# A change to a kernel

A Trainium2 kernel in Tile. Each change is traced through the code before it is run; then its result is given, and at the end why.

## The inputs

From the reference program:

~~~python
D_MODEL = 1024
BATCH = 1
SEQ = 1024
DEPTH = 2
HEAD_DIM = 64
N_HEADS_A = D_MODEL // (2 * HEAD_DIM)
N_HEADS_B = D_MODEL // (2 * HEAD_DIM)
N_HEADS_C = D_MODEL // (2 * HEAD_DIM)
A_WIDTH = N_HEADS_A * HEAD_DIM
B_WIDTH = N_HEADS_B * HEAD_DIM
HYB_IN = 3 * A_WIDTH + 3 * B_WIDTH + N_HEADS_B
DIFF_QK = 2 * N_HEADS_C * HEAD_DIM
DIFF_V = N_HEADS_C * 2 * HEAD_DIM
D_FF = 2816
CONV_WIDTH = 3
ROPE_THETA = 10000.0
DILATED_PATTERNS = ((128, 1), (512, 4), (2048, 16))
BLOCK_Q = 128
NORM_EPS = 1e-6
SUBLN_EPS = 1e-5
N_EVEN = (DEPTH + 1) // 2
N_ODD = DEPTH // 2
kernel_name = "hybrid_dilated_fox_diffattn_convglu"
_drawn_inputs = setup_inputs
def setup_inputs(seed: int = 0) -> dict:
    key = jax.random.key(seed)
    ks = jax.random.split(key, 20)
    nrm = lambda k, shape, fan_in: jax.random.normal(k, shape, jnp.float32) * fan_in ** -0.5
    return {
        "x": jax.random.normal(ks[0], (BATCH, SEQ, D_MODEL), jnp.float32),
        "attn_norm": 1.0 + 0.02 * jax.random.normal(ks[1], (DEPTH, D_MODEL), jnp.float32),
        "ffn_norm": 1.0 + 0.02 * jax.random.normal(ks[2], (DEPTH, D_MODEL), jnp.float32),
        "final_norm": 1.0 + 0.02 * jax.random.normal(ks[3], (D_MODEL,), jnp.float32),
        "hyb_w_in": nrm(ks[4], (N_EVEN, D_MODEL, HYB_IN), D_MODEL),
        "hyb_b_f": 2.0 + 0.5 * jax.random.normal(ks[5], (N_EVEN, N_HEADS_B), jnp.float32),
        "hyb_w_out": nrm(ks[6], (N_EVEN, A_WIDTH + B_WIDTH, D_MODEL), A_WIDTH + B_WIDTH),
        "diff_w_qkv": nrm(ks[7], (N_ODD, D_MODEL, 2 * DIFF_QK + DIFF_V), D_MODEL),
        "diff_lambda": 0.1 * jax.random.normal(ks[8], (N_ODD, 4, HEAD_DIM), jnp.float32),
        "diff_subln": 1.0 + 0.02 * jax.random.normal(ks[9], (N_ODD, 2 * HEAD_DIM), jnp.float32),
        "diff_w_out": nrm(ks[10], (N_ODD, DIFF_V, D_MODEL), DIFF_V),
        "ffn_w_up": nrm(ks[11], (DEPTH, D_MODEL, 2 * D_FF), D_MODEL),
        "ffn_conv_w": nrm(ks[12], (DEPTH, CONV_WIDTH, D_FF), CONV_WIDTH),
        "ffn_conv_b": 0.01 * jax.random.normal(ks[13], (DEPTH, D_FF), jnp.float32),
        "ffn_w_down": nrm(ks[14], (DEPTH, D_FF, D_MODEL), D_FF),
    }
def setup_inputs(seed=0):
    import zlib
    import numpy as np
    out = dict(_drawn_inputs(seed))
    spreads = {}
    factors = {'final_norm': 9.043, 'diff_subln': 13.402, 'ffn_conv_b': 7.332}
    for name, (base, spread) in spreads.items():
        noise = np.random.default_rng([zlib.crc32(name.encode()), seed]).standard_normal(out[name].shape)
        drawn = base * np.exp(spread * noise) if base else spread * noise
        out[name] = __import__('jax').numpy.asarray(drawn.astype(out[name].dtype))
    for name, factor in factors.items():
        out[name] = (out[name] * factor).astype(out[name].dtype)
    return out
~~~

## The kernel

This version passes the check below. Parts that the changes do not touch are left out, as marked.

~~~python
import math
from contextlib import ExitStack
import numpy as np
import concourse.bass as bass
import concourse.tile as tile
from concourse import mybir
from concourse._compat import with_exitstack
F32 = mybir.dt.float32
F32R = mybir.dt.float32r
BF16 = mybir.dt.bfloat16
AF = mybir.ActivationFunctionType
ALU = mybir.AluOpType
AX = mybir.AxisListType
PSUM = bass.MemoryType.PSUM
DRAM = bass.MemoryType.DRAM
P = 128
T = 1024
D = 1024
NK = D // P
HT = 512
NF = 22
DFF = 2816
EPS = 1e-6
SUBEPS = 1e-5
BIG = 3.0e38
NEG = -1.0e30
LAM_INIT = 0.8 - 0.6 * math.exp(-0.3 * 1)
PC = 528
def f(ap):
    return ap.bitcast(F32)
def drain(gen):
# ... lines 32 to 39 stand in the diff
        self.npj = 0
        self.wq, self.wt, self.wnext, self.wstop = [], {}, 0, 1 << 30
    def setup(self):
        nc, tc, a = self.nc, self.tc, self.a
        E = self.ctx.enter_context
        self.cp = E(tc.tile_pool(name="cp", bufs=1))
        self.big = E(tc.tile_pool(name="big", bufs=32))
        self.wp = E(tc.tile_pool(name="wp", bufs=5))
        self.dr = E(tc.tile_pool(name="dr", bufs=1, space=DRAM))
        self.banks = {"A": 2, "B": 1, "O": 1}
        pool = E(tc.tile_pool(name="ps", bufs=1, space=PSUM))
        self.pools = {t: pool for t in self.banks}
        trunk = self
        class Psum:
            @staticmethod
            def tile(shape, dt, name, tag):
                ring = trunk.pmap.get(tag, [tag])
                k = trunk.pcnt.get(tag, 0)
                trunk.pcnt[tag] = k + 1
                bank = ring[k % len(ring)]
                return trunk.pools[bank].tile(shape, dt, name=name, tag=bank, bufs=trunk.banks[bank])
        self.psp = Psum
        self.gn = self.cp.tile([P, 40], F32, name="gn")
        nc.sync.dma_start(self.gn, a["gn"])
        self.ones = self.cp.tile([P, P], F32, name="ones")
        nc.gpsimd.memset(self.ones, 1.0)
    def setup2(self):
        nc, a, cp, ap = self.nc, self.a, self.cp, self.ap
        t1, t2 = (ap.tile([P, T], F32, name="e", tag="e", bufs=self.ebufs)[:, :HT] for _ in range(2))
        self.ident = cp.tile([P, P], F32, name="ident")
        self.put(self.ident, a["ident"])
# ... lines 71 to 73 left out
        self.put(t1[:, :P], a["mqk"])
        nc.vector.tensor_copy(self.mqk, t1[:, :P])
        self.subg = cp.tile([P, 1], F32, name="subg")
        self.put(self.subg, a["subg"])
        lt, lp, ls = t2[:, :256], t2[:, 256:384].rearrange("p (a d) -> p a d", a=2), t2[:, 384:386]
        self.put(lt, a["lam"].broadcast_to([P, 256]))
# ... lines 80 to 85 left out
        nc.vector.tensor_scalar(self.nlam, self.nlam, -LAM_INIT, None, ALU.add)
        nc.vector.tensor_scalar(self.subg, self.subg, 1.0 - LAM_INIT, None, ALU.mult)
    def wadd(self, src, n):
        self.wq.append((src, n))
# ... lines 90 to 92 left out
    def wadd_made(self, make):
        self.wq.append((make, HT))
        return len(self.wq) - 1
    def wget(self, i, ahead=4):
        nc = self.nc
        while self.wnext <= min(i + ahead, len(self.wq) - 1, self.wstop):
# ... lines 99 to 120 left out
    def mm3(self, ps, wh, wl, nh, nl, first, last, **kw):
        mm = self.mm
        mm(ps, wh, nh, start=first, stop=False, **kw)
        mm(ps, wh, nl, start=False, stop=False, **kw)
        mm(ps, wl, nh, start=False, stop=last, **kw)
    def mm3v(self, ps, nh, nl, wh, wl, first, last):
        mm = self.mm
        mm(ps, nh, wh, start=first, stop=False)
        mm(ps, nh, wl, start=False, stop=False)
        mm(ps, nl, wh, start=False, stop=last)
    def split(self, hi, lo, src, scale=None):
        nc = self.nc
        if scale is None:
            nc.scalar.activation(hi, src, AF.Copy)
            nc.vector.tensor_tensor(lo, src, f(hi), ALU.subtract)
        else:
            nc.scalar.activation(hi, src, AF.Copy, scale=scale)
            nc.vector.scalar_tensor_tensor(lo, src, scale, f(hi), ALU.mult, ALU.subtract)
    def rsqrt_cols(self, pool, src, w, scale, eps, out=None):
# ... lines 140 to 143 left out
        if isinstance(eps, float):
            nc.vector.tensor_scalar(x, src, scale, eps, ALU.mult, ALU.add)
        else:
            nc.vector.scalar_tensor_tensor(x, src, scale, eps, ALU.mult, ALU.add)
# ... lines 148 to 151 left out
        nc.vector.tensor_scalar(z, z, -0.5, 1.5, ALU.mult, ALU.add)
# ... lines 153 to 157 left out
    def put(self, dst, src):
        self.nc.sync.dma_start(dst, src)
    def store(self, dst, src):
        self.nc.gpsimd.dma_start(dst, src)
    def cols_to_dram(self, pool, cols, w, row):
# ... lines 163 to 167 left out
        self.put(row.rearrange("o (b q) -> (o b) q", q=P), s[:w])
# ... lines 169 to 180 left out
    def norm_a(self, st, c, half, src, gi):
        nc = self.nc
        if gi is not None:
            g = self.gn[:, gi * 8 + c:gi * 8 + c + 1]
            st["h"][c, half] = self.big.tile([P, HT], F32R, name="nh", tag="big")
# ... lines 186 to 193 left out
    def norm_b(self, st, c, half, src, gi, sq):
        nc = self.nc
        if gi is not None:
            g = self.gn[:, gi * 8 + c:gi * 8 + c + 1]
            st["l"][c, half] = self.big.tile([P, HT], F32R, name="nl", tag="big")
            nc.vector.scalar_tensor_tensor(st["l"][c, half], src, g, f(st["h"][c, half]),
                                           ALU.mult, ALU.subtract)
        if c:
            nc.vector.tensor_tensor(st["acc"][half], st["acc"][half], sq, ALU.add)
    def norm_chunk(self, st, c, half, src, gi):
        self.norm_b(st, c, half, src, gi, self.norm_a(st, c, half, src, gi))
# ... lines 205 to 227 left out
    def g_mm(self, ps, idx, n, half, ks=range(NK)):
        for k in ks:
# ... lines 230 to 232 left out
    def out_heads(self, o, half, k):
        if k not in self.odirect:
            self.split_out(o, half, None, self.od[0][k], self.od[1][k], 0)
            return
        self.O[k, half] = (self.big.tile([P, HT], F32R, name="oh_", tag="big"),
                           self.big.tile([P, HT], F32R, name="ol_", tag="big"))
        self.split(*self.O[k, half], o)
    def split_out(self, o, half, scale, dst_h, dst_l, r):
# ... lines 241 to 243 left out
        self.split(hi, lo, o, scale)
        c = slice(half * HT, (half + 1) * HT)
        self.store(dst_h[r:r + P, c], f(hi))
        self.store(dst_l[r:r + P, c], f(lo))
# ... lines 248 to 255 left out
    def rope_b(self, ab, x2, half, scale, dst, r):
        nc, ap = self.nc, self.ap
        c = slice(half * HT, (half + 1) * HT)
        ts = []
        for tab in (self.tabs[1], self.tabs[0]):
            t = ap.tile([P, HT], F32, name="rt2", tag="rt2", bufs=2)
            nc.vector.tensor_tensor(t, x2, tab[:, c], ALU.mult)
            ts.append(t)
        for d, op in ((0, ALU.subtract), (1, ALU.add)):
            nc.vector.tensor_tensor(ab[d], ab[d], ts[d], op)
# ... lines 266 to 271 left out
    def job_rope(self, s1, s2, n, scale, dst, r):
        w1, w2 = self.wadd8(s1), self.wadd8(s2)
        def gen():
# ... lines 275 to 281 left out
        return Job(gen, 4 * 8 * 0.64)
    def job_plain(self, src, n, scale, dst, r):
        nc = self.nc
        w = self.wadd8(src)
        def gen():
# ... lines 287 to 293 left out
        return Job(gen, 2 * 8 * 0.64)
    def job_v(self, src, n, nh, dv, dst, fg=None):
# ... lines 296 to 298 left out
        def gen():
            for tb in range(8):
                ps = self.pj()
                yield from self.v_mm(ps, n, idx, N, tb)
                self.v_out(ps, n, nh, dv, dst, tb)
                if fg is not None:
                    nc.vector.scalar_tensor_tensor(self.fg[:, tb * 8:tb * 8 + 8], ps[:, 256:264],
                                                   n["rc"][:, tb:tb + 1],
                                                   self.bf[:, tb * 8:tb * 8 + 8], ALU.mult, ALU.add)
            if fg is not None:
                self.forget(self.fg)
        return Job(gen, 8 * 8 * 0.33)
    def v_mm(self, ps, n, idx, N, tb, ks=range(NK)):
        t = slice(tb % 4 * P, (tb % 4 + 1) * P)
        for k in ks:
# ... lines 314 to 318 left out
    def v_out(self, ps, n, nh, dv, dst, tb):
        di, h0 = dst
        v = self.ap.tile([P, HT], F32R, name="so_h", tag="so_h", bufs=self.sbufs).rearrange("p (h d) -> p h d", h=nh)
        self.split(v[:, :, 0:dv], v[:, :, dv:], ps[:, :256].rearrange("p (h d) -> p h d", h=nh),
                   n["rc"][:, tb:tb + 1])
        self.store(self.vd[di][h0:h0 + nh, :, tb, :].rearrange("h p d -> p h d"), f(v))
    def forget(self, z):
        nc, ap = self.nc, self.ap
        t = ap.tile([P, 64], F32, name="fg_t", bufs=1)
        lf = ap.tile([P, 64], F32, name="fg_l", bufs=1)
        nc.vector.tensor_scalar(t, z, -1.0, None, ALU.mult)
        nc.vector.tensor_tensor(t, t, z, ALU.min)
        nc.scalar.activation(t, t, AF.Exp)
        nc.scalar.activation(t, t, AF.Ln, bias=1.0)
        nc.vector.scalar_tensor_tensor(lf, z, 0.0, t, ALU.min, ALU.subtract)
        pre = ap.tile([P, 64], F32, name="fg_p", bufs=1)
        nc.gpsimd.memset(pre[:, 0:8], 0.0)
        for tb in range(1, 8):
            nc.vector.tensor_tensor(pre[:, tb * 8:tb * 8 + 8], pre[:, tb * 8 - 8:tb * 8],
                                    lf[:, tb * 8 - 8:tb * 8], ALU.add)
        ps = self.small()
        self.mm(ps[:, :64], self.tri, lf, start=True, stop=False)
        self.mm(ps[:, :64], self.ones, pre, start=False, stop=True)
        cs = t
        nc.vector.tensor_copy(cs, ps[:, :64])
        pt = self.small()
        self.flipped(pt[:64, :P], cs, self.ident)
        s = ap.tile([64, P], F32, name="fg_s", bufs=1)
        nc.scalar.activation(s, pt[:64, :P], AF.Copy)
        self.cd = self.dr.tile([8, 8, P], F32, name="cd")
        self.put(self.cd.rearrange("a b q -> (a b) q"), s)
    def job_load(self, O, k, after):
        def gen():
            for half in range(2):
                c = slice(half * HT, (half + 1) * HT)
# ... lines 354 to 371 stand in the diff
                        wh, wl = self.wget(idx[m])
                        s = slice(i * P, (i + 1) * P)
# ... lines 374 to 380 stand in the diff
            ev.append((R - at["cl"], 0, i, u.load, 0.0, 0.0))
            for r in range(4):
                ev.append((R + r, 1, i, *u.rows[r]))
                for g, x in enumerate(u.tr[r]):
                    ev.append((R + r + at["ct"] + 0.5 * g, 3, i, *x))
                if r % 2:
                    for g, x in enumerate(u.pv[r // 2]):
                        ev.append((R + r + at["cp"] + 0.5 * g, 4, i, *x))
            R += 4
            e = R - 1 + at["cp"] + 0.5 * (len(u.pv[1]) - 1)
            late = [0.02, 0.04, 0.06] if u.fast else [at["cf1"], at["cf2"], at["cf3"]] if u.fin else []
            for dt, fn in zip(late, u.fin):
                ev.append((e + dt, 5, i, fn, 0.0, 0.3))
            ev.append((e + (late[-1] if late else 0.0), 6, i, lambda: None, 0.0, 0.0))
        return ev
    pinned = (5,)
    def weave(self, ev, jobs, deadline, margin):
        ev.sort(key=lambda e: (e[0], e[1]))
        ftotal = sum(j.cost for j in jobs)
        C, L, c, l, first = [], [], 0.0, 0.0, {}
        for k, e in enumerate(ev):
            if e[1] == 0:
                first[e[2]] = k
            c += e[4]
            l += e[5]
            C.append(c)
            L.append(l)
        pts = [(0, 0.0)]
        for u, nj in sorted(deadline.items()):
            pts.append((first[u - margin], sum(j.cost for j in jobs[:nj])))
        pts.append((len(ev) - 1, ftotal))
# ... lines 412 to 417 left out
        st = {"job": 0, "gen": None, "done": 0.0}
        fins = set()
        lastq = max(k for k, e in enumerate(ev) if e[1] == 1)
        def fill(upto, final=False):
            while st["done"] < upto and st["job"] < len(jobs):
                jb = jobs[st["job"]]
                if st["gen"] is None:
                    if jb.after is not None and jb.after not in fins and not final:
                        return
                    st["gen"] = jb.gen()
                try:
                    st["done"] += next(st["gen"])
                except StopIteration:
                    st["job"] += 1
                    st["gen"] = None
        for k, (tm, kind, i, fn, cost, load) in enumerate(ev):
            if kind == 0 and i in deadline:
                while st["job"] < deadline[i]:
# ... lines 436 to 441 left out
            if kind == 6:
                fins.add(i)
# ... lines 444 to 447 left out
        assert st["job"] == len(jobs), (st["job"], len(jobs))
    def load_k(self, comps):
        ks = self.ap.tile([P, T], F32R, name="KS", tag="KS", bufs=self.kbufs)
        o = 0
        for h, l, r, n in comps:
            for src, b in ((h, 0), (l, 64)):
                self.put(f(ks[b + o:b + o + n]), src[r:r + n, :])
            o += n
        return ks
    def load_q(self, comps, half):
        c = slice(half * HT, (half + 1) * HT)
        qss = []
        for comp in comps:
            both = [self.ap.tile([P, HT], F32R, name=x, tag=x, bufs=self.qbufs) for x in ("QS", "QL")]
            for t, part in zip(both, (0, 1)):
                for b in (0, 64):
                    o = b
                    for x in comp:
                        self.put(f(t[o:o + x[3]]), x[part][x[2]:x[2] + x[3], c])
                        o += x[3]
            qss.append(both)
        return qss
    def scores(self, d, ks, q, i4, k0, w, diag):
        mm = self.mm
        qi = slice(i4 * P, (i4 + 1) * P)
        mm(d[:, :w], q[0][:, qi], ks[:, k0:k0 + w], start=True, stop=False)
        mm(d[:, :w], q[1][:, qi], ks[:, k0:k0 + w], start=False, stop=diag is None)
# ... lines 475 to 477 left out
    def logits(self, ks, q, i4, W, in1, mask, e, out):
        init = BIG
        for k0, w in [(0, 384), (384, 256)] if W == 640 else [(k, min(W - k, HT)) for k in range(0, W, HT)]:
            last = k0 + w == W
            d = self.psp.tile([P, HT], F32, name="D", tag="D")
            self.scores(d, ks, q, i4, k0, w, (w - P, mask) if last and mask is not None else None)
            a = out if last else self.ap.tile([P, 1], F32, name="mn", tag="mn", bufs=4)
            self.nc.vector.tensor_tensor_reduce(out=e[:, k0:k0 + w], in0=d[:, :w], in1=in1(k0, w), scale=1.0,
                                                scalar=init, op0=ALU.add, op1=ALU.min, accum_out=a)
            init = a
    def flip(self, L, half, i4, g):
# ... lines 489 to 491 left out
        def fn():
# ... lines 493 to 502 left out
            self.split(ph[:, :n, r], pl[:, :n, r], t[:, :n * P].rearrange("p (j q) -> p j q", j=n))
        return fn, n * 0.11, 2 * (n * P * 0.00104 + 0.1)
    def values(self, L, V, half, p, g, mms, end):
        nb = 4 * half + 2 * p + 2
        js = range(4 * g, min(4 * g + 4, nb))
        def fn():
            if p == 0 and g == 0:
                L["o"] = self.psp.tile([P, HT], F32, name="O", tag="O")
            ph, pl = L["ph"].pop((p, g))
# ... lines 512 to 518 left out
    def unit(self, L, V, half, load, row, mms, end, npass, fin, fast=False):
# ... lines 520 to 529 left out
    def units_AB(self, h0, qrows, krows):
# ... lines 531 to 533 left out
        def mk(half, m):
            L = {"ph": {}, "e": {}}
            def load():
# ... lines 537 to 542 left out
                if half == 0:
                    v = ap.tile([P, 8, 128], F32R, name="V", tag="V", bufs=3)
                    self.put(f(v), self.vd[0][h0 + m])
                    H["v"].append(v)
                    if not isA:
                        nb = ap.tile([P, T], F32, name="ncb", tag="tab", bufs=2)
                        row = self.cd.rearrange("b h q -> h b q")[h0 + m - 8:h0 + m - 7]
                        self.put(nb.rearrange("p (b q) -> p b q", q=P), row.broadcast_to([P, 8, P]))
                        H["nb"].append(nb)
            def row(i4):
                i = 4 * half + i4
                W = (i + 1) * P
# ... lines 555 to 557 left out
                    st = ap.tile([P, 4], F32, name="st", tag="st", bufs=6)
# ... lines 559 to 571 left out
            def end(o):
# ... lines 573 to 578 left out
                nc.vector.tensor_tensor(o2[64 * m:64 * m + 64], o[:64], t, ALU.add)
# ... lines 580 to 583 left out
    def units_C(self, hd, qC, kC, fast=False):
        nc = self.nc
        H = {}
        def mk(half):
            L = {"ph": {}, "e": {}}
            def load():
# ... lines 590 to 596 left out
                self.put(f(v), self.vd[1][hd, :, 4 * half:4 * half + 4, :])
                H["v"].append(v)
                L["l"] = ap.tile([P, 2, 4], F32, name="ls", tag="ls", bufs=3)
            def row(i4):
                W = (4 * half + i4 + 1) * P
                def fn():
                    ap = self.ap
                    nm = ap.tile([P, 2], F32, name="nm", tag="nm", bufs=6)
                    e = [ap.tile([P, T], F32, name="e", tag="e", bufs=self.ebufs) for _ in range(2)]
# ... lines 606 to 617 left out
                    nc.vector.scalar_tensor_tensor(e[0][:, :W], e[1][:, :W], c[:, 1:2], e[0][:, :W],
                                                   ALU.mult, ALU.add)
# ... lines 620 to 627 left out
                ra = L["ra"] = self.ap.tile([P, HT], F32, name="Ra", tag="Ra", bufs=1)
                nc.scalar.activation(ra, o, AF.Copy)
            fin = [lambda: self.fin_C1(L), lambda: self.fin_C2(hd, half, L, fast),
                   lambda: self.fin_C3(hd, half, L)]
            return self.unit(L, lambda j: H["v"][j // 4][:, j % 4], half, load, row, mms, end, 3, fin, fast)
        return [mk(half) for half in range(2)]
    def fin_C1(self, L):
        nc, l1 = self.nc, L["l"][:, 0]
        pt = self.small()
        pr = self.ap.tile([P, 4], F32, name="pr", tag="pr", bufs=2)
        for tb in range(4):
            s = slice(tb * P, (tb + 1) * P)
            self.flipped(pt[:, s], L["ra"][:, s], self.ident)
        for tb in range(4):
            s = slice(tb * P, (tb + 1) * P)
            nc.scalar.activation(pt[:, s], pt[:, s], AF.Square, accum_out=pr[:, tb:tb + 1])
        ep = self.ap.tile([P, 8], F32, name="ep", tag="ep", bufs=2)[:, :4]
        nc.vector.scalar_tensor_tensor(ep, l1, SUBEPS, l1, ALU.mult, ALU.mult)
        L["r"] = self.rsqrt_cols(self.ap, pr, 4, 1.0 / P, ep)
    def fin_C2(self, hd, half, L, fast):
        ap = self.ap
        if fast:
            ri = self.spread(L["r"], ap, ("rt2", 2))
        else:
            row = self.dr.tile([1, HT], F32, name=f"sr{hd}_{half}")
            self.cols_to_dram(ap, L["r"], 4, row)
            ri = ap.tile([P, HT], F32, name="rt2", tag="rt2", bufs=2)
            self.put(ri, row.broadcast_to([P, HT]))
        L["ri"] = ri
    def fin_C3(self, hd, half, L):
# ... lines 658 to 664 stand in the diff
        src = {"1": a["wgate"], "2": a["wup"]}
        def raw(fc, name):
            if (fc, name) not in R:
                tag, bufs = ("sc", self.nsc) if (fc, name) == (0, "12") else ("wq", self.nwq)
                t = R[fc, name] = self.fp.tile([P, HT], F32, name="wq", tag=tag, bufs=bufs)
                i = int(name[1]) - 1
                self.put(t, src[name[0]][l, fc][:, i * HT:(i + 1) * HT])
            return R[fc, name]
        def sum_(dst, x, y, op):
            nc.gpsimd.tensor_tensor(dst, x, y, op)
            return dst
        def made(fc, p):
            def make():
                if p in (1, 2):
                    return raw(fc, "1%d" % p)
                if p == 6:
                    for x in ("11", "21", "22"):
                        raw(fc, x)
                    y = R[fc, "S1"] = self.fp.tile([P, HT], F32, name="wq", tag="wq", bufs=self.nwq)
                    sum_(y, R[fc, "21"], R[fc, "22"], ALU.add)
                    sum_(R[fc, "21"], R[fc, "11"], R[fc, "21"], ALU.subtract)
                    return sum_(R[fc, "11"], y, R[fc, "11"], ALU.subtract)
                if p == 7:
                    raw(fc, "12")
                    return R[fc, "21"]
                if p == 5:
                    return R[fc, "S1"]
                if p == 3:
                    return sum_(R[fc, "12"], R[fc, "12"], R[fc, "11"], ALU.subtract)
                return R[fc, "22"]
            return make
        order = self.ffn_order()
        for fc, p in order:
            if fc < self.NH and p in (1, 2):
                W[fc, p] = self.wadd(src["1"][l, fc][:, (p - 1) * HT:p * HT], HT)
            else:
                W[fc, p] = self.wadd_made(made(fc, p))
        D = {}
        for q in range(4):
            for k in range(NF):
# ... lines 705 to 719 stand in the diff
                    order.append((fc + 1, -p))
        return order
    def block_mm(self, ps, w, b):
        wh, wl = self.wget(w)
        first, last, b = b
        for k in range(4):
            s = slice(k * P, (k + 1) * P)
            self.mm3(ps, wh[:, s], wl[:, s], *b[k], first and k == 0, last and k == 3, skip_group_check=True)
    def ffn_up(self, l, plan, blocks, down):
        nc, fp = self.nc, self.fp
        cw = fp.tile([P, 4 * NF], F32, name="cw")
        self.put(cw, self.a["cw"][l])
        order, W, _ = plan
        h0, h1 = slice(0, HT), slice(HT, T)
        ps, s, g, v, late = {}, {}, {}, {}, []
        def scratch():
            return fp.tile([P, HT], F32, name="sc", tag="sc", bufs=self.nsc)
        def gate(fc):
            g[fc] = fp.tile([P, T + 2], F32, name="g", tag="g", bufs=self.ng)
# ... lines 739 to 747 stand in the diff
            first, last = p in (1, 6, 5), p in (2, 4, 3)
            if first:
# ... lines 750 to 759 stand in the diff
            elif p == 2:
                gate(fc)
                nc.scalar.activation(g[fc][:, 2:2 + HT], t, AF.Copy)
# ... lines 763 to 772 stand in the diff
                conv(fc)
            else:
                nc.vector.tensor_tensor(s[fc, 0], s[fc, 0], t, ALU.add)
                late.append(fc)
            if p == 7 and fc + 1 < self.NH:
                back(fc + 1)
        def conv(fc):
            gt, c0 = g.pop(fc), fc * 4
            x = v[fc] = fp.tile([P, T], F32, name="v", tag="v", bufs=2)
            nc.scalar.activation(x, gt[:, 0:T], AF.Identity, scale=cw[:, c0:c0 + 1], bias=cw[:, c0 + 3:c0 + 4])
            for j in (1, 2):
                nc.vector.scalar_tensor_tensor(x, gt[:, j:j + T], cw[:, c0 + j:c0 + j + 1], x,
                                               ALU.mult, ALU.add)
            silu = nc.scalar.activation(x, x, AF.Silu)
            if fc == NF - 1:
                with self.tc.issue_after(silu.ins if hasattr(silu, "ins") else silu):
                    nc.scalar.preload_act_table_set("natural_log_exp_and_others")
        def close():
            while late:
                fc = late.pop(0)
                x = v.pop(fc)
                nc.vector.tensor_tensor(x[:, h0], x[:, h0], s.pop((fc, 0)), ALU.mult)
                nc.vector.tensor_tensor(x[:, h1], x[:, h1], s.pop((fc, 3)), ALU.mult)
                self.store(self.act[l][fc], x)
        def run():
            for fc, p in rest:
                todo = bool(late)
# ... lines 800 to 806 stand in the diff
        def lead(n):
            for _ in range(n):
                step(*rest.pop(0))
        return lead, run
    def acts(self, l):
        fp, acts = self.fp, []
        def act(i):
            while len(acts) <= min(i + 3, 4 * NF - 1):
                q, k = divmod(len(acts), NF)
                raw = fp.tile([P, HT], F32, name="ar", tag="sc", bufs=self.nsc)
                self.put(raw, self.act[l][k][:, q // 2 * HT:(q // 2 + 1) * HT])
                hi, lo = (fp.tile([P, HT], F32R, name=x, tag="bt", bufs=self.nbt) for x in ("ah", "al"))
                self.split(hi, lo, raw)
                acts.append((hi, lo))
            return acts[i]
        return act
    def ffn_down(self, l, plan, act, h, after, mid):
        nc, fp = self.nc, self.fp
        D = plan[2]
        for q in range(4):
            hf, mh = divmod(q, 2)
            ps = [self.pj(t) for t in (("A", "A", "B", "O"), ("S", "S", "Q", "Q"))[mh]]
            def put(m, c):
                t = 4 * mh + m
                o = slice(c.start - hf * HT, c.stop - hf * HT)
                nc.vector.tensor_tensor(h[t, hf][:, o], h[t, hf][:, o], ps[m][:, o], ALU.add)
                after(t, c)
            self.pmap["small"] = ["A"] if q == 3 else ["Q"]
            end = NF - 3
            for k in range(end):
                b = act(q * NF + k)
                wh, wl = self.wget(D[q, k])
                for m in range(4):
                    s = slice(m * P, (m + 1) * P)
                    self.mm3(ps[m], wh[:, s], wl[:, s], *b, k == 0, False, skip_group_check=True)
                if k == 6:
                    for m in range(4 * mh, 4 * mh + 4):
                        c = slice(hf * HT, (hf + 1) * HT)
                        h[m, hf] = fp.tile([P, HT], F32, name="h", tag="wq", bufs=self.nwq)
                        self.put(h[m, hf], self.parts[l][m][:, c])
                    if q == 2:
                        mid()
            parts = [slice(0, HT)] if q < 3 or l == 0 else [slice(0, 256), slice(256, HT)]
            tail = [(act(q * NF + k), self.wget(D[q, k])) for k in range(end, NF)]
            for c in parts:
                for m in range(4):
                    s = slice(m * P, (m + 1) * P)
                    for i, (b, (wh, wl)) in enumerate(tail):
                        self.mm3(ps[m][:, c], wh[:, s], wl[:, s], b[0][:, c], b[1][:, c], False,
                                 i == 2 and c.stop == HT, skip_group_check=True)
                    put(m, slice(c.start + hf * HT, c.stop + hf * HT))
    def token_blocks(self, st, gi, half, m, src):
        self.nc.vector.scalar_tensor_tensor(src, src, self.gn[:, gi * 8 + m:gi * 8 + m + 1],
                                            st["rb"][:, half * HT:(half + 1) * HT], ALU.mult, ALU.mult)
    def run(self):
        nc, tc, a = self.nc, self.tc, self.a
        self.setup()
        dr = self.dr
        dt = lambda name, rows, k: [dr.tile([rows, T], F32, name=f"{name}{i}") for i in range(k)]
        qA, kA = dt("qA", 256, 4), dt("kA", 256, 4)
        qB, kB = dt("qB", 512, 2), dt("kB", 512, 2)
        qC, kC = dt("qC", 512, 4), dt("kC", 512, 4)
        self.vd = [dr.tile([16, P, 8, 128], F32, name="v0"), dr.tile([8, P, 8, 256], F32, name="v1")]
        ods = [[[dr.tile([P, T], F32, name=f"od{l}{i}_{c}") for c in range(8)] for i in range(2)]
               for l in range(2)]
# ... lines 872 to 878 stand in the diff
        stF = [self.norm_new() for _ in range(2)]
        H = [None, None]
        Os = [{}, {}]
        self.odirect = (6, 7)
        cs = [slice(hf * HT, (hf + 1) * HT) for hf in range(2)]
        def out_jobs(l, w, base):
            st, gi, O = stF[l], 2 * l + 1, Os[l]
            def add(src, norm):
                def b(m, half):
                    t = f(self.big.tile([P, HT], F32R, name="rt", tag="big"))
                    self.store(t, src(m)[:, cs[half]])
                    return t
                def e(m, half, ps, t):
                    nc.vector.tensor_tensor(t, t, ps, ALU.add)
                    self.store(parts[l][m][:, cs[half]], t)
                    if norm:
                        self.norm_chunk(st, m, half, t, None)
                return b, e
            def stats():
                self.norm_cols(st, 0)
                yield 0.4
# ... lines 900 to 913 stand in the diff
            jobs = [self.job_load(O, k, last(k)) for k in range(4)]
# ... lines 915 to 922 stand in the diff
        n = stA[0]
        w = a["wqkA"]
        piece = lambda g, i: self.wadd(w[g][:, i * HT:(i + 1) * HT], HT)
        vpiece = lambda i: self.wadd(a["wvA"][0][:, i * HT:(i + 1) * HT], HT)
        w1a, w2a, v0, v1, w1b, w2b, v2, v3 = (piece(0, 0), piece(1, 0), vpiece(0), vpiece(1),
                                              piece(0, 1), piece(1, 1), vpiece(2), vpiece(3))
        J0 = [self.job_rope(w[2], w[3], n, None, kA, 0),
              self.job_rope(w[4], w[5], n, -0.125, qA, P),
              self.job_rope(w[6], w[7], n, None, kA, P),
              self.job_v(a["wvA"][1], n, 4, 64, (0, 4))]
        for g in range(2):
            w = a["wqkB"]
            J0 += [self.job_v(a["wvB0"], n, 4, 64, (0, 8), True) if g == 0 else
                   self.job_v(a["wvB1"], n, 4, 64, (0, 12))]
            for p in range(2 * g, 2 * g + 2):
                J0 += [self.job_plain(w[2 * p], n, -0.125, qB, p * P),
                       self.job_plain(w[2 * p + 1], n, None, kB, p * P)]
        J0 += out_jobs(0, a["woA"], lambda m: a["xT"][m * P:(m + 1) * P, :])
        O0 = "woA7"
        F0 = self.plan_ffn(0)
        J1 = []
        n = stA[1]
        vC0 = first_v(a["wvC"][0], 256)
        for g in range(4):
            w = a["wqkC"]
            if g:
                J1 += [self.job_v(a["wvC"][g], n, 2, P, (1, 2 * g))]
            J1 += [self.job_rope(w[4 * g], w[4 * g + 1], n, -0.125, qC, g * P),
                   self.job_rope(w[4 * g + 2], w[4 * g + 3], n, None, kC, g * P)]
        J1 += out_jobs(1, a["woC"], lambda m: hs[m])
# ... lines 953 to 961 left out
        self.od, self.O = ods[0], Os[0]
        nc.scalar.preload_act_table_set("natural_log_exp_and_others")
        self.ap = ap = es.enter_context(tc.tile_pool(name="ap0", bufs=2))
        st = n = stA[0]
# ... lines 966 to 970 left out
        for c in range(NK):
# ... lines 972 to 976 left out
            for half in range(2):
                self.norm_chunk(st, c, half, xc[:, cs[half]], 0)
            if c in (1, 3):
                self.wget([v1, w2b][c // 2], 0)
        self.put(C, a["cos"])
        self.put(S, a["sin"])
        self.setup2()
        xq = [self.pj(t) for t in ("A", "A", "B", "O")]
# ... lines 985 to 997 left out
        for half in range(2):
# ... lines 999 to 1002 left out
        for half in range(2):
            self.norm_rows(st, half, ap, ("rt2", 2))
            for t in (C, S):
                nc.vector.tensor_tensor(t[:, cs[half]], t[:, cs[half]], st["rb"][:, cs[half]], ALU.mult)
        self.tabs = (C, S)
        for half in range(2):
# ... lines 1009 to 1017 left out
        drain(J0[0].gen())
        self.Mt = ap.tile([P, T + P], F32, name="Mt", bufs=1)
        self.put(self.Mt, a["mt"])
        self.put(self.tri, a["tri"])
        self.put(self.bf, a["bf"].broadcast_to([P, 64]))
# ... lines 1023 to 1037 left out
        def channel(l, es, w7, F, after, mid):
            st, gi = stF[l], 2 * l + 1
            self.bank_pool(S=2, Q=2)
            self.bank_map(gu=["A", "S"], dn=["Q", "B", "Q"], small=["O"])
            o7 = []
            for i in range(2):
                raw = self.wp.tile([P, PC], F32, name="wr", tag="wr", bufs=self.wraw)[:, :HT]
                nc.sync.dma_start(raw, a[w7][:, i * HT:(i + 1) * HT])
                o7.append([self.big.tile([P, HT], F32R, name="o7", tag="big") for _ in range(2)])
                self.split(*o7[i], raw)
# ... lines 1048 to 1058 left out
            def bt():
                nbt[0] += 1
                return small() if nbt[0] <= 24 else self.big.tile([P, HT], F32R, name="bt", tag="big")
            def cut(p, t):
                B.setdefault(p, []).append((bt(), bt()))
                self.split(*B[p][-1], t)
# ... lines 1065 to 1067 left out
            lead(2)
            x = [wq() for _ in range(8)]
            for m in range(8):
                self.put(x[m], parts[l][m][:, cs[1]])
            for m in range(8):
                ps = self.pj("dn")
                wh, wl = (t[:, m % 4 * P:(m % 4 + 1) * P] for t in o7[m // 4])
                self.mm3(ps, wh, wl, *Os[l][7, 1], True, True)
                nc.vector.tensor_tensor(x[m], x[m], ps, ALU.add)
                self.norm_chunk(st, m, 1, x[m], None)
                self.store(parts[l][m][:, cs[1]], x[m])
            b0 = [wq() for _ in range(4)] + [f(small()) for _ in range(4)]
            for m in (0, 4, 1, 5, 2, 6, 3, 7):
                self.put(b0[m], half0[m])
            lead(2)
            self.norm_cols(st, 1)
            lead(2)
            self.norm_rows(st, 1, fp, ("sc", self.nsc))
            lead(self.nlead - 6)
            T2 = {}
            sub = ALU.subtract
            tt = nc.vector.tensor_tensor
            for k in range(4):
                for m in (k, k + 4):
                    self.token_blocks(st, gi, 1, m, x[m])
                if k % 2 == 0:
                    z = fp.tile([P, T], F32, name="v", tag="v", bufs=2)
                T2[k] = z[:, cs[k % 2]]
                tt(b0[k], x[k], b0[k], sub)
                tt(T2[k], x[k + 4], b0[k], sub)
# ... lines 1098 to 1111 stand in the diff
                cut(3, x[k + 4])
            lead(2)
            for k in range(4):
                cut(4, T2[k])
            run()
            h = H[l] = {}
            self.ffn_down(l, F, act, h, after, mid)
            return es
        st1 = stA[1]
        pend = []
        def flush():
            for m, hf, sq in pend:
                self.norm_b(st1, m, hf, H[0][m, hf], 2, sq)
            del pend[:]
        def after0(m, c):
            hf = c.start // HT
            if (m, hf) == (0, 0):
                st1["acct"] = st1["sqt"] = lambda half=0: self.fp.tile([P, HT], F32, name="sc", tag="sc",
                                                                       bufs=self.nsc)
            sq = self.norm_a(st1, m, hf, H[0][m, hf], 2)
            flush()
            pend.append((m, hf, sq))
            self.store(hs[m][:, cs[hf]], H[0][m, hf])
        def mid0():
            flush()
            self.norm_cols(st1, 0)
            self.norm_rows(st1, 0, self.fp, ("sc", self.nsc))
        es = channel(0, es, O0, F0, after0, mid0)
        flush()
        self.pmap["small"], self.pmap["gu"] = ["S"], ["A", "A", "B", "O"]
        n = stA[1]
        vq = [self.pj("gu") for _ in range(4)]
# ... lines 1144 to 1154 left out
        self.od, self.O = ods[1], Os[1]
# ... lines 1156 to 1162 left out
        self.put(C, a["cos"])
        S = n["rb"]
        for hf in range(2):
            c = cs[hf]
            nc.vector.tensor_tensor(C[:, c], C[:, c], n["rb"][:, c], ALU.mult)
            t = ap.tile([P, HT], F32, name="rt1", tag="rt1", bufs=2)
            self.put(t, a["sin"][:, c])
# ... lines 1170 to 1176 left out
        for j in J1[:2]:
            drain(j.gen())
# ... lines 1179 to 1191 left out
        def after1(m, c):
# ... lines 1193 to 1202 left out
            nc.vector.tensor_tensor(acc[hf][:, o], acc[hf][:, o], sq, ALU.add)
            if m == 7 and hf:
                self.finish(acc[hf][:, o], H[1], c)
        es = channel(1, es, O1, F1, after1, lambda: self.finish(acc[0], H[1], cs[0]))
        es.close()
    def finish(self, acc, h, c):
# ... lines 1209 to 1219 left out
        for m in range(8):
            y = f(self.big.tile([P, HT], F32R, name="y", tag="big"))[:, :n * P]
            nc.vector.scalar_tensor_tensor(y, h[m, c.start // HT][:, c.start % HT:c.start % HT + n * P],
                                           self.gn[:, 32 + m:33 + m], rp, ALU.mult, ALU.mult)
            self.put(self.out[m * P:(m + 1) * P, c], y)
# ... lines 1225 to 1239 left out
def _layout(i):
# ... lines 1241 to 1267 left out
    r["wdown"] = i["ffn_w_down"].reshape(2, NF, P, D)
    cw = np.concatenate([i["ffn_conv_w"], i["ffn_conv_b"][:, None]], axis=1)
    r["cw"] = cw.reshape(2, 4, NF, P).transpose(0, 3, 2, 1).reshape(2, P, 4 * NF)
# ... lines 1271 to 1299 left out
~~~

## The check

Each version is built for the chip and then run in the instruction-level simulator with its race detector on. The run must end, and the outputs must be finite and agree with the reference within bounds. A version can fail by a data race, a semaphore race, a deadlock, NaN or inf, wrong values, a read of memory that it has not written, or a refusal by the build. The simulator fills memory that was never written with NaN and refuses most reads of bytes that still belong to an earlier tile. Tile gives a tile its slot at its first write; tiles of one tag take their slots in the order in which the code first writes them, while other ready work may be reordered; a deadlock over slots is found when the kernel is built. The race detector takes semaphore waits and drains, with what follows from them, as order. Queue order serves between TensorE's matmuls and transposes, except in the row-tile case below; on another engine it does not order a compute instruction's write after an earlier compute instruction's read, whatever the distance. It also counts as data races, when nothing orders them, two engines on one PSUM bank and 32-partition quadrant, reads included; two matmuls from different row tiles of one tiling mode into one bank and quadrant; and two Pool instructions in which different Q7 cores both read or both write the same 16 partitions, the cores being counted from each operand's start partition. A wait on an engine's compute instruction covers its earlier compute instructions. Most reads of SBUF or PSUM bytes last written under another tensor's name are refused, padding included.

## Change 1, to the kernel above

~~~diff
--- before.py
+++ after.py
@@ -32,8 +32,8 @@
     for _ in gen:
         pass
 class Job:
-    def __init__(self, gen, cost, after=None):
-        self.gen, self.cost, self.after = gen, cost, after
+    def __init__(self, gen, cost, after=None, fetch=None):
+        self.gen, self.cost, self.after, self.fetch = gen, cost, after, fetch
 class Trunk:
     def __init__(self, ctx, tc, a, out):
         self.ctx, self.tc, self.nc, self.a, self.out = ctx, tc, tc.nc, a, out
@@ -354,18 +354,19 @@
                 O[k, half] = (self.big.tile([P, HT], F32R, name="oh_", tag="big"),
                               self.big.tile([P, HT], F32R, name="ol_", tag="big"))
                 for i in range(2):
-                    self.put(f(O[k, half][i]), self.od[i][k][:, c])
+                    self.store(f(O[k, half][i]), self.od[i][k][:, c])
             yield 0.0
         return Job(gen, 0.0, after)
     def job_out(self, w, ks, halves, O, base, evict, after, depth=5):
         idx = [self.wadd(w[m][:, ks[0] * P:(ks[-1] + 1) * P], len(ks) * P) for m in range(8)]
+        todo, nxt = [(m, half) for m in range(8) for half in halves], []
+        def fetch():
+            while todo and len(nxt) < depth:
+                nxt.append(base(*todo.pop(0)))
         def gen():
-            todo = [(m, half) for m in range(8) for half in halves]
-            nxt = [base(*todo.pop(0))]
             for m in range(8):
                 for half in halves:
-                    while todo and len(nxt) < depth:
-                        nxt.append(base(*todo.pop(0)))
+                    fetch()
                     t = nxt.pop(0)
                     ps = self.pj()
                     for i, k in enumerate(ks):
@@ -374,7 +375,7 @@
                         self.mm3(ps, wh[:, s], wl[:, s], *O[k, half], k == ks[0], k == ks[-1])
                         yield 0.64
                     evict(m, half, ps, t)
-        return Job(gen, 8 * len(halves) * len(ks) * 0.64, after)
+        return Job(gen, 8 * len(halves) * len(ks) * 0.64, after, fetch)
     def events(self, units, at):
         ev, R = [], 0
         for i, u in enumerate(units):
@@ -658,7 +659,7 @@
         nc, ra, ri = self.nc, L["ra"], L["ri"]
         nc.vector.scalar_tensor_tensor(ra, ra, self.subg, ri, ALU.mult, ALU.mult)
         self.out_heads(ra, half, hd)
-    NH = 9
+    NH = 10
     def plan_ffn(self, l):
         a, nc = self.a, self.nc
         R, W = {}, {}
@@ -705,15 +706,13 @@
                 D[q, k] = self.wadd(a["wdown"][l, k][:, (q % 2) * HT:(q % 2 + 1) * HT], HT)
         return order, W, D
     def ffn_order(self):
-        early = [(f0 + i, p) for f0 in range(0, self.NH - 1, 2) for p in (1, 2) for i in (0, 1)]
-        early += [(self.NH - 1, p) for p in (1, 2)]
-        late = early[-5:]
-        order = early[:-5]
+        early = [(f0 + i, p) for f0 in range(0, self.NH, 2) for p in (1, 2) for i in (0, 1)]
+        order, late = early[:-5], early[-5:]
         self.nlead = len(order)
-        for p in (6, 7, 5, 3, 4):
+        for p in (6, 5, 7, 3, 4):
             order += [(0, p), late.pop(0)]
         for fc in range(1, NF):
-            for p in (6, -1, 7, 5, -2, 3, 4):
+            for p in (6, -1, 5, 7, -2, 3, 4):
                 if p > 0:
                     order.append((fc, p))
                 elif fc + 1 < NF and fc + 1 >= self.NH:
@@ -739,9 +738,9 @@
             nc.vector.memset(g[fc][:, 0:2], 0.0)
         def back(fc):
             s[fc, 0] = scratch()
-            self.put(s[fc, 0], self.early[fc - 1][0])
+            self.put(s[fc, 0], self.early[fc][0])
             gate(fc)
-            self.put(g[fc][:, 2:2 + HT], self.early[fc - 1][1])
+            self.put(g[fc][:, 2:2 + HT], self.early[fc][1])
         def bank(fc, p):
             return ps[fc, {1: "a", 2: "a", 6: "b", 7: "b", 4: "b", 5: "c", 3: "c"}[p]]
         def step(fc, p):
@@ -750,10 +749,12 @@
                 ps[fc, {1: "a", 6: "b", 5: "c"}[p]] = self.pj({1: "A", 6: "S", 5: "Q"}[p])
             t = bank(fc, p)
             self.block_mm(t, W[fc, p], (first, last, blocks[p]))
-            if p in (1, 2) and 0 < fc < self.NH:
+            if p in (1, 2) and fc < self.NH:
                 x = scratch()
                 nc.scalar.activation(x, t, AF.Copy)
-                self.store(self.early[fc - 1][p - 1], x)
+                self.store(self.early[fc][p - 1], x)
+                if (fc, p) == (1, 2):
+                    back(0)
             elif p == 1:
                 s[fc, 0] = scratch()
                 nc.scalar.activation(s[fc, 0], t, AF.Copy)
@@ -763,10 +764,10 @@
             elif p == 6:
                 s[fc, 2] = scratch()
                 nc.vector.tensor_tensor(s[fc, 2], s[fc, 0], t, ALU.add)
-            elif p == 7:
+            elif p == 5:
                 s[fc, 3] = scratch()
                 nc.vector.tensor_tensor(s[fc, 3], s[fc, 0], t, ALU.add)
-            elif p == 5:
+            elif p == 7:
                 nc.vector.tensor_tensor(s[fc, 3], s[fc, 3], t, ALU.add)
             elif p == 3:
                 nc.vector.tensor_tensor(g[fc][:, 2 + HT:2 + T], s[fc, 2], t, ALU.add)
@@ -800,7 +801,7 @@
                 step(fc, p)
                 if todo:
                     close()
-                if (fc, p) == (NF - 1, 5):
+                if (fc, p) == (NF - 1, 7):
                     down()
             close()
         rest = list(order)
@@ -872,7 +873,7 @@
         parts = [[dr.tile([P, T], F32, name=f"hp{l}_{m}") for m in range(8)] for l in range(2)]
         hs = [dr.tile([P, T], F32, name=f"hs{m}") for m in range(8)]
         self.parts = parts
-        self.early = [[dr.tile([P, HT], F32, name=f"e{c}_{i}") for i in range(2)] for c in range(self.NH - 1)]
+        self.early = [[dr.tile([P, HT], F32, name=f"e{c}_{i}") for i in range(2)] for c in range(self.NH)]
         half0 = [dr.tile([P, HT], F32, name=f"nt{m}") for m in range(8)]
         self.act = [[dr.tile([P, T], F32, name=f"act{l}_{c}") for c in range(NF)] for l in range(2)]
         stA = [self.norm_new() for _ in range(2)]
@@ -900,14 +901,21 @@
                 self.norm_rows(st, 0, self.ap, ("rt2", 2))
                 yield 0.9
             def blocks():
-                for m in range(8):
-                    t = f(self.big.tile([P, HT], F32R, name="t0", tag="big"))
-                    self.put(t, parts[l][m][:, cs[0]])
-                    self.token_blocks(st, gi, 0, m, t)
-                    self.store(half0[m], t)
-                    st["h"][m, 0], st["l"][m, 0] = (self.big.tile([P, HT], F32R, name=x, tag="big")
-                                                    for x in ("nh", "nl"))
-                    self.split(st["h"][m, 0], st["l"][m, 0], t)
+                ts = []
+                for m in range(10):
+                    if m < 8:
+                        t = f(self.big.tile([P, HT], F32R, name="t0", tag="big"))
+                        self.put(t, parts[l][m][:, cs[0]])
+                        ts.append(t)
+                    if m == 0:
+                        rest.fetch()
+                    if 0 < m < 9:
+                        self.token_blocks(st, gi, 0, m - 1, ts[m - 1])
+                        self.store(half0[m - 1], ts[m - 1])
+                    if m > 1:
+                        hl = (self.big.tile([P, HT], F32R, name=x, tag="big") for x in ("nh", "nl"))
+                        st["h"][m - 2, 0], st["l"][m - 2, 0] = hl
+                        self.split(st["h"][m - 2, 0], st["l"][m - 2, 0], ts[m - 2])
                 yield 0.0
             last = lambda k: 4 * k + 3 if l == 0 else 2 * k + 1
             part = lambda m: parts[l][m]
@@ -915,8 +923,9 @@
             jobs += [self.job_out(w, [0, 1, 2, 3], [0, 1], O, *add(base, False), last(3))]
             jobs += [self.job_load(O, k, last(k)) for k in range(4, 6)]
             jobs += [self.job_out(w, [4, 5, 6, 7], [0], O, *add(part, True), 29 if l == 0 else 13)]
+            rest = self.job_out(w, [4, 5, 6], [1], O, *add(part, False), 27 if l == 0 else 14, 3)
             jobs += [Job(stats, 1.3), Job(blocks, 0.0)]
-            jobs += [self.job_out(w, [4, 5, 6], [1], O, *add(part, False), 27 if l == 0 else 14, 3)]
+            jobs += [rest]
             return jobs
         def first_v(src, N):
             return [self.wadd(src[:, i * 2 * N:(i + 1) * 2 * N], 2 * N) for i in range(4)]
@@ -1098,14 +1107,14 @@
                 cut(6, T2[k])
             lead(2)
             for k in range(4):
-                tt(x[k], x[k + 4], x[k], sub)
-                cut(7, x[k])
+                cut(5, b0[k])
             self.wstop = F[1][1, 6]
             lead(2)
             for k in range(4):
                 tt(T2[k], b0[k + 4], T2[k], sub)
             for k in range(4):
-                cut(5, b0[k])
+                tt(x[k], x[k + 4], x[k], sub)
+                cut(7, x[k])
             self.wstop = 1 << 30
             lead(2)
             for k in range(4):
~~~

### Trace

1. The hunks in order.
- `Job` gains `fetch`.
- `job_load` moves its DMAs from sync to the Pool queue.
- `job_out` moves `todo, nxt` out of `gen` behind `fetch()` (tag "big").
- `NH` goes from 9 to 10.
- `ffn_order` becomes 6,5,7,3,4.
- `back` and the early stores index `early[fc]`, and fc 0 is now also spilled and returned by `back(0)` (tags "sc", "g").
- `step` swaps the p 5 and p 7 bodies, banks S and Q.
- `down()` is keyed on 7.
- `self.early` has 10 pairs.
- `blocks` is pipelined over three stages and calls `rest.fetch()`. `rest` is named.
- In `channel`, cuts 5 and 7 trade places.

2. `job_load`. `self.store(f(O[k, half][i]), self.od[i][k][:, c])` runs a plain F32 to F32 copy through `nc.gpsimd.dma_start`. The Trainium skill ties casts and accumulation to SWDGE and the plain DMA transpose to HWDGE; a plain copy is allowed on either. The source `od` is written by Pool DMAs too, and one queue does not order a DMA's read after an earlier DMA's write, so the wait must come from the tracked DRAM tile. `od` is a `dr.tile`, so Tile records the read after write and emits the semaphore wait.

3. `job_out`. Before, `nxt` began with one base, then filled to `depth`; now `fetch()` fills to `depth` at the first trip. For depth 5 the first trip has 5 tiles in both, and each later trip pops one and refills. At the last trip `todo` is empty and `nxt` holds one entry, so 16 bases serve 16 pops (8 for one half). `idx` is still made at construction. `rest` is built after the other two `job_out` calls as before, since `Job(stats)` and `Job(blocks)` call no `wadd`, so the weight queue order holds.

4. `rest.fetch()` inside `blocks`: is `rest` bound, and is its source written? The closure runs only in the weave, after `rest = ...`. It reads `parts[l][m][:, cs[1]]` for m 0, 1, 2, which the first `job_out` (halves [0, 1], `e` storing to parts) wrote under the same tiles. `rest`'s `after` guards O[6,1], which `base` does not touch. The early call is sound for data.

5. `blocks` indices. m=0: load t0_0 and fetch. m=1: load t0_1, scale 0. m=2: load t0_2, scale 1, split 0. m=5: load 5, scale 4, split 3. m=8: scale 7, split 6. m=9: split 7. Every split follows its scale, and all 8 of each occur. `hl` unpacks two tiles.

6. Could the 32 "big" slots deadlock? Held across `blocks` at most: O[4..7] half 1, 8 tiles; 3 "rt"; 16 "nh"/"nl"; and t0 in transit. When t0_7 is asked for, t0_5, t0_6 and t0_7 are unfinished in code order, with 5 pairs: 8+3+10+3 = 24. At the last pair: 8+3+16+1 = 28. Each earlier t0 is freed by instructions already emitted. Afterwards 27 stay until `rest` runs, and late O[6,1] and O[7,1] are inside the 8. The norm scratch lines are left out; four slots of margin remain, and `acc[0]` is consumed in `stats` before `blocks`.

7. `ffn_order`. Early has 20 entries: (0,1),(1,1),(0,2),(1,2),...,(8,1),(9,1),(8,2),(9,2). `order` takes 15, `nlead` = 15, and `late` = (7,2),(8,1),(9,1),(8,2),(9,2). Five pops empty it. The leads run 2+2+2+9 = 15, then (0,6)+(7,2), (0,5)+(8,1), (0,7)+(9,1), (0,3)+(8,2), and `run` starts at (0,4). The cuts come as 6, 5, 7, 3, 4, so each block set is cut before its step.

8. Is the early spill read back before it is written? (0,1) is position 0, (0,2) position 2, (1,2) position 3, where `back(0)` reads `early[0][0]` and `early[0][1]`. Both were stored earlier, in DRAM tiles under tracking. For fc=9, `back(9)` is called at (8,7), and (9,2) ended within fc 0's steps. At (9,7) `fc + 1 < self.NH` is false, and (10,1),(10,2) come through -1,-2 because 10 >= NH. None is skipped or doubled. `self.early` indices reach 9 of 10.

9. Arithmetic. Bank b accumulates 6, 7, 4; bank c 5, 3. New p 5: s3 = s0 + P5. New p 7: s3 += P6+P7. The sum P1+P5+P6+P7 equals the old one. p 3 reads s2 + P5+P3, and p 4 adds P6+P7+P4, unchanged. The start flags sit on 6 and 5, still first in their banks. DVE reads a bank mid-group as before, with `skip_group_check=True` on every matmul of `block_mm` as before, and the skill says that the hardware allows a synchronised read of a partial sum; Tile serialises TensorE's writes and DVE's reads of one tile's bank. In A, (8,1) and (9,1) are open together: two banks, A=2, with (7,2)'s copy emitted earlier.

10. Made weights. p 6 makes S1, then changes "21" and "11". p 5 returns S1, p 7 loads "12" and returns "21", p 3 subtracts into "12". No make in order 6,5,7,3,4 needs a later one. For fc < 10 "12" is first written at 7, after S1's last use, so "wq" pressure falls slightly. At fc=9: 11,21,22,S1, next 11, 12, next 12, the same seven at most as at fc=8 before.

11. "sc" tag: raw (0,"12") is made by the prefetch at position 15 (19 = 15+4), and its last sum by position 17. Around it are s00, s02 and a transient x; then s03 and s10. The old peak (s00, raw12, s02, x, then s03, s10) had the same members. `nsc` is in omitted lines; no growth appears.

12. `channel`. b0[k] = x[k]-b0[k], T2 = x[k+4]-b0[k]; cut 5 reads b0[k], which nothing later alters. T2 = b0[k+4]-T2 follows cut 6. x[k] = x[k+4]-x[k] follows its last other read. The values equal the old ones. "bt" order: 4 for b0[4..7], 8, 8, release of four, then 8, the same shape. `wstop` at F[1][1,6] is position 25, and the next lead reaches only 22; by then cut 5 frees b0[0..3], as x[0..3] were freed before. Its initial setting is left out, but (0,6) keeps its offset from the leads.

13. `conv(0)` asks for a "v" slot while both T2 tiles live until cut 4. That already held at (0,3), whose position among the leads is unchanged, and ready cuts may be scheduled past it. `down()` still fires at the third step of fc 21.

14. No fault was found. The riskiest new access is `rest.fetch()` holding three "big" slots through `blocks`; the count of 28 of 32, with every t0 freed by earlier splits, closes it. The residue is slot sizes in omitted lines. Forecast: it passes.

Verdict before the run: it passes the check (chance of passing: 86 in 100).

### Result

The version passed the check. It also gave the right result on a Trainium2 chip.

## Why change 1 passed

A near version produced NaN or inf:

~~~text
NonfiniteError: e0_0_151 has 65536 nan elements, 100%
~~~

From that version to this one:

~~~diff
--- before.py
+++ after.py
@@ -754,4 +754,6 @@
                 nc.scalar.activation(x, t, AF.Copy)
                 self.store(self.early[fc][p - 1], x)
+                if (fc, p) == (1, 2):
+                    back(0)
             elif p == 1:
                 s[fc, 0] = scratch()
@@ -804,5 +806,4 @@
             close()
         rest = list(order)
-        back(0)
         def lead(n):
             for _ in range(n):
~~~

The delicate edit is sending fc 0 through DRAM. `if p in (1, 2) and fc < self.NH:` now stores its two partial results to `self.early[0]`, and `back(0)` loads them again. Tile can order that load after the stores only if the code emits the stores first.

The order opens (0,1), (1,1), (0,2), (1,2). Placed under `if (fc, p) == (1, 2):`, `back(0)` comes after the stores at positions 0 and 2, so the load depends on both writes.

The near version called `back(0)` directly after `rest = list(order)`, when `ffn_up` is entered and before any `lead`. Nothing had written `e0_0` then, so no write existed to wait for. The message reports `e0_0_151` with 65536 NaN elements, 100%. That is 128 × 512, one whole `[P, HT]` tile, consistent with a load of untouched DRAM that the simulator fills with NaN.

For later chunks, `back(fc + 1)` at p 7 follows their stores. The last, (9,2), ends right after (0,4), long before (8,7).

The deciding rule comes from the check and the message: the simulator fills memory that was never written with NaN, and a load of such DRAM, as of `e0_0` here, stops the run. That code order fixes which write a read depends on follows from Tile's tracking of access history.

The trace in hindsight. The forecast was right. Step 8 decided it: stores at positions 0 and 2, `back(0)` at 3, the spot where the near version broke.

Recounted: 15 leads, 24 and 28 "big" slots, position 25 for (1,6), prefetch up to 22, and 24 `bt()` tiles from three cuts of 8.

Step 14 named `rest.fetch()` as the riskiest access; the near run points to step 8's read instead. Steps 6, 11, 12 and 13 rested partly on left-out lines (norm scratch, `nsc`, the pool sizes, the initial `wstop`). The pass settles those doubts for the build and the simulator, and the right result on the chip was reported separately.

To carry over. When a value kept on chip is changed to go out to DRAM and come back, find the place in code order where the reload is emitted and confirm that every store of that value to the DRAM tile stands before it; a reload emitted first does not wait for those stores.
